# A change to a kernel

A Trainium2 kernel in raw Bass. Each change is traced through the code before it is run; then its result is given, and at the end why.

## The inputs

From the reference program:

~~~python
D_MODEL = 1024
BATCH = 1
SEQ = 512
DEPTH = 1
CHUNK = 64
EPS = 1e-6
A_HEADS = 8
A_KV_HEADS = 2
A_HEAD_DIM = 64
A_GROUP = A_HEADS // A_KV_HEADS
A_WINDOW = 128
A_WINDOW_CHUNKS = A_WINDOW // CHUNK
REL_BUCKETS = 32
REL_MAX_DIST = 128
B_HEADS = 4
B_KEY_DIM = 128
B_VAL_DIM = 128
B_CONV = 4
B_CONV_CH = 2 * B_HEADS * B_KEY_DIM + B_HEADS * B_VAL_DIM
MEM_LEN = 256
X_HEADS = 4
X_HEAD_DIM = 128
N_GROUPS = 4
EXPERTS_PER_GROUP = 8
N_EXPERTS = N_GROUPS * EXPERTS_PER_GROUP
TOP_K_IN_GROUP = 2
D_EXPERT = 256
IN_SIZES = (A_HEADS * A_HEAD_DIM, A_KV_HEADS * A_HEAD_DIM, A_KV_HEADS * A_HEAD_DIM,
            B_HEADS * B_KEY_DIM, B_HEADS * B_KEY_DIM, B_HEADS * B_VAL_DIM, B_HEADS * B_VAL_DIM,
            B_HEADS, B_HEADS, D_MODEL, D_MODEL)
IN_COLS = sum(IN_SIZES)
kernel_name = "hybrid_swa_gdn_hmoe_block"
~~~

The reference program's inputs, by name, type and shape:

~~~text
x: float32 [1, 512, 1024]
mem: float32 [1, 256, 1024]
rel_bias_table: float32 [32, 8]
norm_mix_g: float32 [1, 1024]
w_in: float32 [1, 1024, 4872]
a_sink: float32 [1, 8]
b_conv_w: float32 [1, 4, 1536]
b_A_log: float32 [1, 4]
b_dt_bias: float32 [1, 4]
b_norm_g: float32 [1, 128]
w_up_a: float32 [1, 512, 1024]
w_up_b: float32 [1, 512, 1024]
w_out: float32 [1, 1024, 1024]
norm_x_g: float32 [1, 1024]
norm_mem_g: float32 [1, 1024]
w_cq: float32 [1, 1024, 512]
w_ck: float32 [1, 1024, 512]
w_cv: float32 [1, 1024, 512]
w_co: float32 [1, 512, 1024]
norm_ffn_g: float32 [1, 1024]
w_group_router: float32 [1, 1024, 4]
b_group_router: float32 [1, 4]
w_expert_router: float32 [1, 1024, 32]
b_expert_router: float32 [1, 32]
w_exp_gate: float32 [1, 32, 1024, 256]
w_exp_up: float32 [1, 32, 1024, 256]
w_exp_down: float32 [1, 32, 256, 1024]
norm_final_g: float32 [1024]
~~~

## The kernel

This version passes the check below. Parts that the changes do not touch are left out, as marked.

~~~python
import itertools
from contextlib import ExitStack
import numpy as np
import concourse.bass as bass
from concourse import mybir
F32 = mybir.dt.float32
F32R = mybir.dt.float32r
I32 = mybir.dt.int32
ALU = mybir.AluOpType
ACT = mybir.ActivationFunctionType
AX = mybir.AxisListType.X
P = 128
T = 512
# ... lines 14 to 17 left out
A_HEADS, A_DIM, WIN = 8, 64, 64
A_KEYS = 3 * WIN
BIAS_W = 192
B_HEADS = 4
# ... lines 22 to 35 left out
BLOCK = 16
BANKS = 8
TURN = 32
# ... lines 39 to 49 left out
K_ID, K_INCL, K_STRICT, K_ONES, K_SEED, K_LEVEL = 0, 1, 2, 3, 4, 5
K_COLS = (K_LEVEL + 2) * P
K_BLOCK = K_COLS
# ... lines 53 to 61 left out
def constants():
# ... lines 63 to 68 left out
    for n, b in enumerate(LEVELS[:2]):
        blk = i // b
        m = ((blk[:, None] % 2 == 1) & (blk[None, :] == blk[:, None] - 1)).astype(np.float32)
        c[:, (K_LEVEL + n) * P:(K_LEVEL + n + 1) * P] = m
    column_of, row_of = 4 * (i[:, None] % 32 // 8) + i[None, :] // 32, i[None, :] % BLOCK
    c[:, K_SEED * P:(K_SEED + 1) * P] = column_of == row_of
    c[:, K_BLOCK:K_BLOCK + P // BLOCK] = i[:, None] // BLOCK == np.arange(P // BLOCK)
# ... lines 76 to 85 left out
    nf = np.maximum(n, 1).astype(np.float32)
    large = exact + (np.log(nf / exact).astype(np.float32) / np.float32(np.log(128 / exact)) * (nb - exact)).astype(np.int32)
    bucket = np.where(rel > 0, nb, 0) + np.where(n < exact, n, np.minimum(large, nb - 1))
    c[bucket, K_BUCKET + np.arange(BIAS_W - 1)] = 1.0
# ... lines 90 to 97 stand in the diff
        return 1
    return 2 if k in ("u", "S") else 0
def job_order():
    jobs = [("vec",)] + [("hT", "mix", t, q) for t in range(NT) for q in range(2)]
# ... lines 102 to 107 left out
            jobs.append(("ss", i // 10))
        if i in (7, 11):
            jobs.append(("st", i // 11))
    jobs += [("ab_k",), ("z", 1, 0), ("ab",), ("z", 1, 1), ("gcum",)]
# ... lines 112 to 118 stand in the diff
            for c in (a, b):
                out.append(("PX", c, n))
        for c in (a, b):
            out += [("ks", c), ("o1", c)] * (c > 0) + [("u", c)] + [("S", c)] * (c < NT - 1) + [("o2", c)]
        return out
    delta = chunk_pair(0, 1) + chunk_pair(2, 3)
    pieces = [("gp", f, kk) if kk < KD - 1 else ("ga", f) for f in range(8) for kk in range(KD)]
    for job in delta:
# ... lines 127 to 132 left out
    pt = [[("pt", t, g) for g in range(4 if t else 2)] for t in range(NT)]
    jobs += sc[0] + [("gb", 0)] + sc[1] + [("gb", 1), ("gb", 2)] + pt[0] + sc[2] + [("gb", 3), ("pv", 0)]
    jobs += pt[1] + sc[3] + [("gb", 4)] + [("ty", c) for c in range(NT)] + [("pv", 1)] + pt[2] + [("gb", 5), ("pv", 2), ("gb", 6), ("gb", 7)]
    jobs += pt[3] + [("hT", "mem", t, q) for t in range(NM) for q in range(2)] + [("pv", 3)]
# ... lines 137 to 140 left out
    turn = [[("hT", "x", t, q) for t in range(NT)] for q in range(2)]
    jobs += [("wp", 1, 0), ("wp", 1, 1), turn[0][0], ("wp", 1, 2), turn[0][1], ("wp", 1, 3), turn[0][2]]
    jobs += [("wo", 1, 0), turn[0][3], ("wo", 1, 1), turn[1][0], ("wo", 1, 2), turn[1][1], ("wo", 1, 3), turn[1][2]]
    jobs += [("ck", 0, 0), turn[1][3], ("ck", 0, 1), ("ck", 1, 0), ("cq", 0), ("cq", 1), ("ck", 1, 1)] + [("xs", t, 0) for t in range(NT)]
    jobs += [("cq", 2), ("xp", 0, 0), ("xp", 1, 0), ("cq", 3), ("xw", 0), ("xw", 1)]
    jobs += [("xs", 0, 1), ("xs", 1, 1), ("xp", 2, 0), ("xp", 3, 0), ("xs", 2, 1), ("xw", 2), ("xw", 3), ("xp", 0, 1), ("xp", 1, 1), ("xv", 0)]
    jobs += [("xs", 3, 1), ("xp", 2, 1), ("xv", 1), ("co", 0, 0), ("xv", 2), ("co", 1, 0), ("xp", 3, 1), ("co", 0, 1), ("xv", 3)]
    turn = [[("hT", "ffn", t, q) for q in range(2)] for t in range(NT)]
    jobs += [turn[0][0], ("co", 1, 1), turn[0][1], turn[1][0], ("co", 2, 0), turn[1][1], ("rt", 0), ("co", 2, 1), ("rt", 1), ("pos", 0)]
    jobs += turn[2] + [("co", 3, 0), ("pos", 1), ("rt", 2), ("hT", "ffn", 3, 0), ("co", 3, 1), ("ra", 3), ("kr", 0), ("hT", "ffn", 3, 1), ("pos", 2), ("kr", 1), ("rt", 3)]
    jobs += [("g0", 0), ("g0", 1), ("pos", 3), ("g0", 2), ("g0", 3), ("ls",), ("gt",), ("most",)]
    return jobs
PARTIAL = ("gp", "wp", "g0", "ra", "xw")
# ... lines 154 to 160 stand in the diff
def split(job):
    return job[0] in ("conv", "z", "ak", "aq", "gp", "ga", "gb", "ua", "ub", "wp", "wo", "cq", "co")
def low_in_place(c):
    return c[0] in ("ua", "ub") or c == ("wo", 0) or (c[0] == "w_in" and (c[1] < C_BQ or c[1] >= C_GA))
def emptied_by(job):
    if job == ("g0", NT - 1):
        return "act"
    if job[0] in PARTIAL or job[0] == "kr":
        return None
    if job in COPIED_BY_DVE:
        return "dve"
    return "act" if job[0] in ON_ACT or job[:2] == ("hT", "ffn") else "dve"
def chunks_of(job):
# ... lines 174 to 178 left out
    if k == "aq":
        return [("w_in", C_AQ + 128 * (job[1] // 2))]
    if k in ("ak", "av"):
        return [("w_in", C_AK)]
    if k in ("gp", "ga"):
        return [("w_in", C_GA + 256 * (job[1] // 2))]
    if k == "gb":
# ... lines 186 to 199 left out
def program(nc, x, mem, rel_bias_table, norm_mix_g, w_in, a_sink, b_conv_w, b_A_log, b_dt_bias, b_norm_g,
# ... lines 201 to 204 left out
    at = {job: n for n, job in enumerate(jobs)}
    nth = {}
    for who in ("act", "dve"):
        for n, job in enumerate(j for j in jobs if emptied_by(j) == who):
# ... lines 209 to 212 left out
    for job in jobs:
# ... lines 214 to 218 left out
    for job in jobs:
# ... lines 220 to 225 left out
    for job in jobs:
# ... lines 227 to 234 left out
    for n, job in enumerate((("kk", 0), ("PX", 0, 1), ("kk", 2), ("PX", 2, 1))):
# ... lines 236 to 243 left out
    for n, job in enumerate(jobs):
        gates, routes = at["G", 0] <= n <= at["ga", 7], n >= at["ra", LAST_TILE]
        if job[0] in ("gp", "ga"):
# ... lines 247 to 253 left out
        elif job[0] in LATE_BANKS:
# ... lines 255 to 258 left out
        if job[0] in ("wp", "xw", "ra"):
            unfinished.add(bank_index[job])
        elif job[0] in ("wo", "xv") or job == ("rt", LAST_TILE):
# ... lines 262 to 268 left out
    with ExitStack() as ctx:
        def sb(name, shape, dt=F32):
            return ctx.enter_context(nc.sbuf_tensor(name, shape, dt))
        def sem(name):
            return ctx.enter_context(nc.semaphore(name))
        bank = ctx.enter_context(nc.psum_tensor("bank", [P, BANKS, 512], F32))
        xres = sb("xres", [P, NT, D])
# ... lines 276 to 286 left out
        rt = sb("rt", [P, 1280])
# ... lines 288 to 304 left out
        qkv = cut(12 * T, "p (i t) -> p i t", i=12)
        gate_a = cut(8 * T, "p (i t) -> p i t", i=8)
        gate_b = qkv[:, 0:8, :]
        zs = cut(NT * T, "p (i h d) -> p i h d", i=NT, h=B_HEADS)
        aqT = cut(4 * T, "p (i t) -> p i t", i=4)
        yaT = aqT
        ybT = qkv[:, 8:12, :]
        akT = cut(T)
        av = cut(NT * P, "p (i t) -> p i t", i=NT)
        bias = rows[:, :, :].rearrange("p t d -> p (t d)")[:, 0:A_HEADS * A_KEYS].rearrange("p (h k) -> p h k", h=A_HEADS)
        o_flat = cut(2 * T)
        o_sb = [o_flat[:, T * c:T * c + T].rearrange("p (h l) -> p h l", h=B_HEADS) for c in range(2)]
# ... lines 317 to 319 left out
        work = {}
        work["a"] = cut(2 * T, "p (b h l) -> p b h l", b=2, h=B_HEADS)
        u_sb = cut(T, "p (h l) -> p h l", h=B_HEADS)
        state = cut(T, "p (h l) -> p h l", h=B_HEADS)
        xres_flat = xres[:, :, :].rearrange("p t d -> p (t d)")
        mem_rows = hT[:, 0:4, :].rearrange("p (m k) t -> p m (k t)", m=NM)
        for home, names in ((xres_flat, ("x", "at", "e", "bgk")),
                            (hT[:, :, :].rearrange("p k t -> p (k t)"), ("xt", "bv", "kd", "aqk"))):
            cut = cutter(home, KD * T)
            for name in names:
                work[name] = cut(2 * T, "p (b h l) -> p b h l", b=2, h=B_HEADS)
        work["p"] = work["e"]
# ... lines 332 to 337 stand in the diff
        diag = gate_a[:, 7, :].rearrange("p (t l) -> p t l", t=NT)
        conv_y, conv_th = gate_a[:, 0:2, :], gate_a[:, 2:4, :]
        conv_sq = [gate_a[:, 4, :], gate_a[:, 5, :]] + [aqT[:, n, :] for n in range(4)]
        ss_rows = [akT, av[:, :, :].rearrange("p i t -> p (i t)")]
        memT = arena[:, 10240:12288].rearrange("p (k m) -> p k m", k=KD)
# ... lines 343 to 359 left out
        gated = rt[:, 0:P]
        hid = gated
        gate_th = gated
        hidT = rt[:, P:2 * P]
# ... lines 364 to 369 left out
        a_log, dt_b = cut(B_HEADS), cut(B_HEADS)
# ... lines 371 to 376 left out
        (sp_m, sp_n, g_tok, beta, g_cum, g_last, gam, e_last, e_kd, s_bk, s_bgk, s_kd, s_bv, s_q) = th16
# ... lines 378 to 391 left out
        before = cut(160, "p (t e) -> p t e", t=NT + 1)
# ... lines 393 to 412 left out
        def const(k):
            return cst[:, k * P:(k + 1) * P]
        ident = const(K_ID)
        def over_heads(m):
            return m.rearrange("p (o l) -> p o l", o=1).to_broadcast([P, B_HEADS, P])
        def per_head(s, c, n=P):
            return s[:, 4 * c:4 * c + 4].rearrange("p (h o) -> p h o", o=1).to_broadcast([P, B_HEADS, n])
# ... lines 420 to 439 left out
        cleared = sem("cleared")
# ... lines 441 to 444 left out
        zth_ready, z_ready, zs_ready = sem("zth_ready"), sem("z_ready"), sem("zs_ready")
        ab_ready, ab_exp = sem("ab_ready"), sem("ab_exp")
        g_ready = sem("g_ready")
        cum_ready, cum_exp = sem("cum_ready"), sem("cum_exp")
# ... lines 449 to 455 stand in the diff
        sub_ready, p_exp, sum_ready, prob_ready = sem("sub_ready"), sem("p_exp"), sem("sum_ready"), sem("prob_ready")
        xmax_ready, xprob_ready = sem("xmax_ready"), sem("xprob_ready")
        merged_ready = sem("merged_ready")
        res_ready = sem("res_ready")
# ... lines 460 to 478 left out
        zero_out = sem("zero_out")
        own_made, own_turned, own_token_ready, own_summed = sem("own_made"), sem("own_turned"), sem("own_token_ready"), sem("own_summed")
        root_ready = sem("root_ready")
        step = {k: sem("step_" + k) for k in ("act", "dve", "pool")}
        def steps(eng, own):
# ... lines 484 to 487 left out
            def mark(ins, s=own):
                ins.then_inc(s, 1)
                count(s)
            def after(ins, s=own):
                ins.then_inc(s, 1)
                eng.wait_ge(s, count(s))
            def tell(s):
                eng.sem_inc(s, 1)
                count(s)
            return after, mark, tell, counted
        def job_done(eng, job):
            eng.wait_ge(done, at[job] + 1)
        def job_empty(eng, job):
            eng.wait_ge(emptied[emptied_by(job)], nth[job])
# ... lines 502 to 529 left out
        def half_bank(o, n):
            return o[:, 0:B_HEADS * P // 2].rearrange("p (h m b) -> p h m b", h=B_HEADS, b=LEVELS[n])
# ... lines 532 to 541 left out
        HALF = P // 2
# ... lines 543 to 584 left out
        def chunk_source(c, lo):
            kind, c0 = c
# ... lines 587 to 605 left out
        def _(sp):
# ... lines 607 to 613 left out
            for n, c in enumerate(chunks):
# ... lines 615 to 619 left out
                for v, j in itertools.product(range(2), range(2)) if interleaved(c) else []:
                    dst = chunk(c).rearrange("p (k j v c) -> p k j v c", j=2, v=2, c=HALF)[:, :, j, v, :]
                    src = w_in[0, :, c[1] + 256 * v + HALF * j:c[1] + 256 * v + HALF * j + HALF].rearrange("(k p) c -> p k c", p=P)
                    sp.dma_start(dst, src).then_inc(chunk_in[n % RING], 16)
                for lo in (0, HALF) if not interleaved(c) else []:
                    dst, src = chunk(c)[lo:lo + HALF, :].rearrange("p (k c) -> p k c", k=4 if c[0] in ("ua", "ub", "wo", "co") else 8), chunk_source(c, lo)
                    if n == 0:
                        dst, src = dst[:, 4:KD], src[:, 4:KD]
                    sp.dma_start(dst, src).then_inc(chunk_in[n % RING], 16)
                if n == RING - 1:
                    for dst, src in small:
                        sp.dma_start(dst, src).then_inc(small_in, 16)
                if n == RING + 1:
                    for dst, src in late:
                        sp.dma_start(dst, src).then_inc(late_in, 16)
# ... lines 635 to 680 left out
            with sp.If(most > CAP):
                sp.wait_ge(down_done, EXPERTS)
                sp.wait_ge(listed, 16 * 2 * NT)
                for r, e, n in rounds(sp):
                    sp.wait_ge(more_pe, n * 4 + 1)
                    for lo in (0, CAP):
                        sp.dma_start(y_all[lo:lo + CAP, :], slot_dest.rearrange("(s e) o -> s (e o)", e=EXPERTS)[bass.ds(r * CAP, CAP), :]).then_inc(more_idx_in, 16)
# ... lines 688 to 690 left out
            sp.dma_start(gain_out, norm_final_g.rearrange("(o d) -> o d", o=1).to_broadcast([P, D])).then_inc(gains_in, 16)
# ... lines 692 to 702 left out
        def _(pool):
# ... lines 704 to 726 left out
            for n in range(4):
                s = slice(n * CHUNK_W // 4, (n + 1) * CHUNK_W // 4)
                pool.wait_ge((lead_hi, w_hi)[n // 2], 1)
                after(pool.tensor_tensor(w_low[:, 0, s], lead[:, s], w_high[:, 0, s].bitcast(F32), ALU.subtract), w_lo if n == 3 else step["pool"])
            for t in range(NT):
                low_of_hT("mix", t)
            job_done(pool, ("hT", "mix", NT - 1, 1))
            for job in jobs:
# ... lines 735 to 750 left out
                for c in {("conv", 1): (0, 1), ("z", 1, 0): (0,), ("z", 1, 1): (1,)}.get(job, ()):
# ... lines 752 to 754 left out
                    gains = gain_b.rearrange("p (o l) -> p o l", o=1).to_broadcast([P, 2, P])
                    for t in range(2):
                        after(pool.tensor_tensor(z[:, t], z[:, t], gains, ALU.mult), zs_ready if t else step["pool"])
                if job == ("aq", 0):
                    job_done(pool, ("ak",))
                    after(pool.memset(pt_prev[0:HALF, :, :], 0.0), cleared)
                if k == "G":
# ... lines 762 to 768 stand in the diff
                if k == "xs":
                    _, t, hp = job
                    pool.wait_ge(xmax_ready, xsum_count[job])
                    pr, over = prob[t][:, 2 * hp:2 * hp + 2], xstat[:, 16 * t + 12 + 2 * hp:16 * t + 14 + 2 * hp]
                    after(pool.tensor_tensor(pr, pr, over.rearrange("p (h o) -> p h o", o=1).to_broadcast([P, 2, MEM]), ALU.mult), xprob_ready)
# ... lines 774 to 789 left out
                if k == "rt" and c == 0:
                    after(pool.memset(before[:, 0, :], 0.0))
                if k == "rt" and c != LAST_TILE - 1:
                    totals(c)
                if k == "rt" and c < NT - 1:
# ... lines 795 to 804 left out
            def column(table, rows_of, i, b):
                e = i * UNROLL + b
                return table[rows_of, e:e + 1] if isinstance(i, int) else table[rows_of, bass.ds(e, 1)]
            def gather(i, b):
                if not isinstance(i, int) or i * UNROLL + b >= DEEP:
                    pool.wait_ge(turned, i * UNROLL + (b + 1 - DEEP))
                pool.tensor_copy(idx[b][0:CAP, :], column(idx_all, slice(0, CAP), i, b)).then_inc(idx_set, 1)
# ... lines 812 to 821 left out
            def put(i, b):
                e1 = i * UNROLL + (b + 1)
                pool.tensor_copy(y_idx[b], column(y_all, slice(0, P), i, b)).then_inc(put_set, 1)
# ... lines 825 to 828 left out
            pool.wait_ge(zero_out, 16)
# ... lines 830 to 846 left out
            with pool.If(most > CAP):
# ... lines 848 to 852 left out
                for r, e, n in rounds(pool):
# ... lines 854 to 864 left out
                    pool.tensor_tensor(idx[0][0:CAP, :], y_idx[1][0:CAP, :], idx[1][0:CAP, :], ALU.subtract).then_inc(more_idx, 1)
# ... lines 866 to 874 left out
            for n in range(2):
                own, two = slice(14 + 2 * n, 16 + 2 * n), slice(2 * n, 2 * n + 2)
# ... lines 877 to 885 left out
        def _(pe):
# ... lines 887 to 908 left out
            def emit(job):
                k, o = job[0], bank_of(job)
                oh4 = o.rearrange("p (h l) -> p h l", h=4)
# ... lines 912 to 969 left out
                if job == ("z", 0, 0):
                    pe.wait_ge(w_hi, 1)
                    for t in range(2):
                        to, tok = o[:, 256 * t:256 * t + 256], slice(t * P, (t + 1) * P)
# ... lines 974 to 1001 left out
                if k == "sc":
                    _, t, g = job
                    if t == 0 and g == 0:
                        for need in (("aq", 3), ("ak",)):
                            job_empty(pe, need)
                    n = A_KEYS if t else P
                    first = t * P - WIN if t else 0
                    for i in range(2):
                        j = 2 * g + i
                        for v in range(2):
                            to = bank_of(("sc", t, g + 2 * v))
                            ins = sums(to[:, i * n:(i + 1) * n], [(aqT[HALF * v:HALF * v + HALF, j, t * P:(t + 1) * P],
                                                                  akT[HALF * v:HALF * v + HALF, first:first + n])])
# ... lines 1015 to 1017 left out
                if k == "pt":
                    _, t, g = job
                    pe.wait_ge(prob_ready, t + 1)
                    s, own = scores_of(t), WIN if t else 0
                    for i in range(4):
                        h = 4 * (g % 2) + i
                        if g < 2:
                            ins = pe.transpose(oh4[:, i], s[:, h, own:own + P], ident)
                        else:
                            ins = sums(oh4[HALF:P, i], [(s[:, h, 0:WIN], ident)])
                    return ins
                if k == "pv":
                    t = job[1]
                    job_empty(pe, ("pt", t, 3 if t else 1))
                    job_empty(pe, ("av",))
                    if t == 1:
                        pe.wait_ge(cleared, 4)
                    parts = [(t, pt_own)] + [(t - 1, pt_prev)] * (t > 0)
                    for n, (tile, probs) in enumerate(parts):
                        for v in range(2):
# ... lines 1038 to 1050 stand in the diff
                    for s, v in waits.get(k, []):
                        pe.wait_ge(s, v)
# ... lines 1053 to 1059 stand in the diff
                    if k == "PX":
                        job_empty(pe, ("P", c, job[2]))
                    if k in ("P", "PX") and LEVELS[job[2]] == HALF:
                        for h in range(B_HEADS):
                            if k == "P":
                                ins = sums(half_bank(o, job[2])[HALF:P, h], [(w["at"][0:HALF, h, HALF:P], w["x"][0:HALF, h, 0:HALF])])
                            else:
                                ins = sums(half_bank(o, job[2])[0:HALF, h], [(w["p"][HALF:P, h, 0:HALF], w["xt"][HALF:P, h, HALF:P])])
                        return ins
                    if k == "u" and c:
                        job_empty(pe, ("ks", c))
                    if k in ("o2", "S"):
                        job_empty(pe, ("u", c))
                    for h in range(B_HEADS):
                        pairs = {
                            "G": lambda: [(g_tok[:, 4 * c + h:4 * c + h + 1].to_broadcast([P, P]), const(K_INCL))],
                            "kk": lambda: [(qkv[:, 4 + h, tok], qkv[:, 4 + h, tok])],
                            "qk": lambda: [(qkv[:, 4 + h, tok], qkv[:, h, tok])],
                            "ks": lambda: [(qkv[:, 4 + h, tok], state[:, h])],
                            "P": lambda: [(w["at"][:, h], w["x"][:, h])],
                            "PX": lambda: [(w["p"][:, h], columns(w["xt"], job[2], True)[:, h])],
                            "u": lambda: [(w["xt"][:, h], w["bv"][:, h])],
                            "o1": lambda: [(qkv[:, h, tok], state[:, h])],
# ... lines 1083 to 1089 stand in the diff
                        else:
                            ins = sums(half_bank(o, job[2])[:, h] if k == "PX" else oh4[:, h], pairs[k]())
                    return ins
                if k in ("ua", "ub"):
                    f = job[1]
# ... lines 1095 to 1105 left out
                if k == "ck":
                    job_empty(pe, ("hT", "mem", NM - 1, 1))
                    i = job[2]
                    return sums(o[:, 0:MEM], [(wide(c0)[:, kk, P * i:P * i + P], memT[:, kk, :]) for kk in range(KD)])
                if k == "cv":
                    job_empty(pe, ("hT", "mem", NM - 1, 1))
# ... lines 1112 to 1114 left out
                if k == "cq":
# ... lines 1116 to 1120 left out
                if k == "xs":
# ... lines 1122 to 1210 left out
            def turn(b, s):
# ... lines 1212 to 1235 left out
            def expert(i, b, turn_next, turn_last=False):
# ... lines 1237 to 1243 left out
                pe.transpose(hidT_bank, hid, ident).then_inc(hidT_done, 1)
# ... lines 1245 to 1272 left out
            with pe.If(most > CAP):
                pe.sem_inc(more_pe, 1)
                pe.wait_ge(y_sb, EXPERTS + 2)
                for r, e, n in rounds(pe):
# ... lines 1277 to 1282 left out
                    pe.transpose(hidT_bank, hid, ident).then_inc(more_pe, 1)
# ... lines 1284 to 1303 left out
        def _(act):
            after, _, tell, _ = steps(act, step["act"])
            def copy(o, i, s, scale=1.0):
                after(nc.scalar.activation(o, i, ACT.Copy, scale=scale), s)
            for dst, src in first:
                act.dma_start(dst, src).then_inc(first_in, 16)
# ... lines 1310 to 1320 left out
            def norm_rows(phase, tiles, source):
                base = NORM_TILES[phase]
                for t in range(tiles):
                    dst = rows[:, t % 2, :] if phase != "mem" else o_flat
# ... lines 1325 to 1344 left out
            for n, job in enumerate(jobs):
                k, o = job[0], bank_of(job)
                oh4 = o.rearrange("p (h l) -> p h l", h=4)
# ... lines 1348 to 1359 left out
                if k == "bias":
                    act.wait_ge(biasf_ready, 1)
                    act.dma_start(bias_rows, bias_f[0:A_HEADS, :].rearrange("p (o c) -> p o c", o=1).to_broadcast([A_HEADS, WIN, BIAS_W])).then_inc(bias_out, 16)
                if job == ("conv", 8):
                    act.wait_ge(bias_out, 16)
                    act.wait_ge(cleared, 2)
                    for lo in (0, WIN):
                        src = bass.AP(tensor=bias_rows.tensor, offset=bias_rows.offset + WIN - 1,
                                      ap=[[BIAS_W - 1, WIN], [WIN * BIAS_W, A_HEADS], [1, 2 * WIN]])
                        act.dma_start(bias[lo:lo + WIN, :, lo:lo + 2 * WIN], src).then_inc(bias_in, 16)
                if job == ("conv", 9):
                    act.wait_ge(cleared, 3)
                    none = xres[:, NT - 1, :].rearrange("p (o d) -> p o d", o=1).to_broadcast([P, 8, D])
                    act.dma_start(y_half.rearrange("(p r h) c -> p r (h c)", r=8, h=2), none).then_inc(zero_out, 16)
# ... lines 1374 to 1399 left out
                if k == "aq":
                    copy(aqT[:, c, :], o, e)
                if k == "ak":
                    copy(akT, o, e)
                if k == "av":
                    copy(av[:, :, :], oh4, e)
                if k in ("ga", "gb"):
                    if k == "ga" and c == 0:
                        act.wait_ge(silu_ready, 12)
                        job_done(act, ("ss", 1))
                    after(nc.scalar.activation((gate_a if k == "ga" else gate_b)[:, c, :], o, ACT.Tanh, scale=0.5), e)
# ... lines 1411 to 1418 left out
                if k == "pt":
                    g = c
                    if g < 2:
                        copy(pt_own[:, 4 * g:4 * g + 4, :], oh4, e)
                    else:
                        copy(pt_prev[HALF:P, 4 * (g - 2):4 * (g - 2) + 4, :], oh4[HALF:P], e)
                if k == "pv":
                    copy(yaT[:, :, c * P:(c + 1) * P], oh4, e)
# ... lines 1427 to 1441 stand in the diff
                        n = 4 * c + h
                        copy(work["kd"][:, c % 2, h], oh4[:, h], kside_ready if h == 3 else step["act"], scale=s_kd[:, n:n + 1])
                    tell(e)
                if k == "tv":
                    for h in range(B_HEADS):
# ... lines 1447 to 1452 stand in the diff
                    copy(ybT[:, :, c * P:(c + 1) * P], oh4, e)
                if job in (("gb", 6), ("cv", 0)):
                    n, y, need = (0, yaT, ("pv", NT - 1)) if k == "cv" else (1, ybT, ("ty", NT - 1))
                    job_empty(act, need)
                    if n == 0:
                        job_done(act, ("hT", "mem", NM - 1, 1))
                    copy(y_hi[:, 4 * n:4 * n + 4, :], y, h_hi_ready["y"])
                if k == "ua":
                    act.wait_ge(merged_ready, c + 1)
                    copy(h_hi[:, c, :], gate_a[:, c, :], h_hi_ready["m"])
                if job == ("gb", 5):
# ... lines 1464 to 1472 left out
                if k == "cq":
                    copy(cqT[:, c, :], o, e, scale=float(P) ** -0.5)
                if k == "xs":
# ... lines 1476 to 1480 left out
                    for i in range(2):
                        h, so = 2 * hp + i, 16 * t
                        n = NORM_TILES["x"] + t
                        ins = nc.scalar.activation(prob[t][:, h, :], o[:, MEM * i:MEM * i + MEM], ACT.Exp, bias=xstat[:, so + 4 + h:so + 5 + h],
                                                   scale=rstd[:, n:n + 1], accum_out=xstat[:, so + 8 + h:so + 9 + h])
# ... lines 1486 to 1522 left out
            def act_experts(i, count):
                for b in range(count):
                    e1, y = i * UNROLL + b + 1, b % DEEP
                    act.wait_ge(gu_done, e1)
                    nc.scalar.activation(gate_th, bank[:, 1, 0:P], ACT.Tanh, scale=0.5).then_inc(gth_ready, 1)
# ... lines 1528 to 1542 left out
            with act.If(most > CAP):
# ... lines 1544 to 1546 left out
                for r, e, n in rounds(act):
                    act.wait_ge(more_pe, n * 4 + 3)
                    nc.scalar.activation(gate_th, bank[:, 1, 0:P], ACT.Tanh, scale=0.5).then_inc(more_gth, 1)
# ... lines 1550 to 1559 left out
        def _(dve):
            after, mark, tell, counted = steps(dve, step["dve"])
            tt, ts, stt = nc.vector.tensor_tensor, nc.vector.tensor_scalar, nc.vector.scalar_tensor_tensor
# ... lines 1563 to 1576 left out
            for t, count in ((0, 1), (1, 1), (2, 2)):
# ... lines 1578 to 1580 left out
                for tile in range(t, t + count):
                    after(ts(diag[:, tile], ident, rstd[:, tile:tile + 1], None, ALU.mult), diag_ready)
            gain_slots = gain_e.rearrange("p (k o) -> p k o", o=1).to_broadcast([P, KD, CAP])
            first_gain_slots = gcol["ffn"].rearrange("p (k o) -> p k o", o=1).to_broadcast([P, KD, CAP])
# ... lines 1585 to 1589 left out
            def silu(i):
                dve.wait_ge(th_ready, i + 1)
                after(stt(out=qkv[:, i, :], in0=conv_th[:, i % 2, :], scalar=1.0, in1=conv_y[:, i % 2, :], op0=ALU.add, op1=ALU.mult), silu_ready)
            def low_of_hT(phase, t):
                dve.wait_ge(h_hi_ready[phase], 2 * t + 1)
                s = (slice(0, P), slice(0, 4), slice(t * P, (t + 1) * P))
                after(tt(h_lo[s], hT[s], h_hi[s].bitcast(F32), ALU.subtract), h_lo_ready[phase])
                if phase == "x" and t >= X_POOL:
                    dve.wait_ge(h_hi_ready[phase], 2 * t + 2)
                    s = (slice(0, P), slice(4, KD), slice(t * P, (t + 1) * P))
                    after(tt(h_lo[s], hT[s], h_hi[s].bitcast(F32), ALU.subtract), h_lo_ready[phase])
            def choose_experts(c):
# ... lines 1602 to 1605 left out
                after(ts(oh[0][:, c, :], iota, sel_e[:, c, 0:1], None, ALU.is_equal))
                after(stt(out=oh[2][:, c, :], in0=iota, scalar=sel_e[:, c, 1:2], in1=oh[0][:, c, :], op0=ALU.is_equal, op1=ALU.add), oh_ready)
                after(ts(oh[1][:, c, :], iota, sel_e[:, c, 1:2], None, ALU.is_equal), oh_ready)
            def invert_blocks(pair):
                after(nc.vector.tensor_copy(solved.rearrange("p k u r -> p (k u r)"), const(K_SEED)))
# ... lines 1611 to 1620 stand in the diff
                by_system = inverse.rearrange("p (s q k) -> p k q s", s=2 * B_HEADS, q=4)
                after(nc.vector.transpose(by_system, solved.rearrange("p k u r -> p (k u r)")))
                per_chunk = inverse.rearrange("p (b h o m) -> p b h o m", b=2, h=B_HEADS, o=1)
                own = cst[:, K_BLOCK:K_BLOCK + P // BLOCK].rearrange("p (o i n) -> p o i n", o=1, n=1).to_broadcast([P, B_HEADS, P // BLOCK, BLOCK])
                for b in range(2):
                    blocks = work["x"][:, b].rearrange("p h (i m) -> p h i m", m=BLOCK)
                    after(tt(blocks, per_chunk[:, b].to_broadcast([P, B_HEADS, P // BLOCK, BLOCK]), own, ALU.mult), x0_ready)
                for b in range(2):
                    after(nc.vector.transpose(work["xt"][:, b].rearrange("p h l -> p (h l)"), work["x"][:, b].rearrange("p h l -> p (h l)")))
            for job in jobs:
                k, o, c = job[0], bank_of(job), job[-1]
                oh4 = o.rearrange("p (h l) -> p h l", h=4)
# ... lines 1633 to 1638 left out
                if job == ("gb", 1):
                    job_empty(dve, ("o2", NT - 1))
# ... lines 1641 to 1646 left out
                if job in (("gb", 1), ("gb", 3)):
                    for ch, h in itertools.product((0, 1) if job[1] == 1 else (2, 3), range(B_HEADS)):
                        n = 4 * ch + h
                        ins = stt(out=zs[:, ch, h], in0=o_sb[ch][:, h], scalar=o_scale[:, n:n + 1], in1=zs[:, ch, h], op0=ALU.mult, op1=ALU.mult)
                        mark(ins) if h < 3 else after(ins, y_ready)
                if mine and k != "rt":
# ... lines 1653 to 1659 left out
                if k == "hT" and mine:
                    _, phase, t, q = job
                    dst = (memT if phase == "mem" else hT)[:, 4 * q:4 * q + 4, t * P:(t + 1) * P]
# ... lines 1663 to 1711 left out
                if k == "gcum":
# ... lines 1713 to 1723 left out
                    after(tt(s_bk, beta, rk16, ALU.mult))
                    after(tt(s_bgk, s_bk, gam, ALU.mult))
                    after(tt(s_kd, rk16, e_kd, ALU.mult))
                    after(ts(s_bv, beta, 0.5, None, ALU.mult), coef_ready)
                if k == "sc":
# ... lines 1729 to 1734 left out
                    after(stt(out=s[:, h0:h0 + 2, :], in0=o[:, 0:2 * n].rearrange("p (h k) -> p h k", h=2), scalar=float(A_DIM) ** -0.5,
                             in1=bias[:, h0:h0 + 2, b0:b0 + n], op0=ALU.mult, op1=ALU.add), e)
                    if g == 3:
# ... lines 1738 to 1742 left out
                        after(tt(stat[:, 0:8], sink, stat[:, 0:8], ALU.subtract), sub_ready)
                if k == "G":
                    b = c % 2
                    dve.wait_ge(coef_ready, 1)
                    for h in range(B_HEADS):
                        ins = ts(work["e"][:, b, h], oh4[:, h], g_cum[:, 4 * c + h:4 * c + h + 1], 0.0, ALU.subtract, ALU.min)
# ... lines 1749 to 1755 stand in the diff
                        mark(ins) if h < 3 else after(ins, ap_ready if k == "kk" else aqk_ready)
# ... lines 1757 to 1774 stand in the diff
                    else:
                        w = columns(xt, job[2], True)
                        after(tt(w, w, half_bank(o, job[2]), ALU.subtract))
                        if width < TURN:
                            after(nc.vector.transpose(x.rearrange("p h l -> p (h l)"), xt.rearrange("p h l -> p (h l)")), e)
                        else:
                            for lo in (0, HALF):
                                even, odd = slice(lo, lo + TURN), slice(lo + TURN, lo + HALF)
                                after(nc.vector.transpose(x[odd, :, even], xt[even, :, odd]), e if lo else step["dve"])
                if k == "ks":
                    dve.wait_ge(v_ready, c + 1)
                    for h in range(B_HEADS):
                        v = work["bv"][:, c % 2, h]
                        ins = stt(out=v, in0=oh4[:, h], scalar=s_bgk[:, 4 * c + h:4 * c + h + 1], in1=v, op0=ALU.mult, op1=ALU.subtract)
                        mark(ins) if h < 3 else after(ins, e)
                if k == "o1":
                    if c == 2:
                        dve.wait_ge(zero_out, 16)
                    after(tt(o_sb[c], oh4, per_head(gam, c), ALU.mult), o1_ready)
                    tell(e)
                if k == "o2":
                    job_done(dve, job)
                    if c == 0:
                        after(nc.vector.tensor_copy(o_sb[0], oh4), o_raw)
                    else:
                        after(tt(o_sb[c], o_sb[c], oh4, ALU.add), o_raw)
                if k == "S":
                    if c == 0:
                        after(nc.vector.tensor_copy(state[:, :, :], oh4), state_ready)
                    else:
                        after(tt(state[:, :, :], state[:, :, :], per_head(e_last, c), ALU.mult))
                        after(tt(state[:, :, :], state[:, :, :], oh4, ALU.add), state_ready)
# ... lines 1807 to 1818 left out
                if k == "wo":
# ... lines 1820 to 1822 left out
                    xs = xres[:, t, 512 * n:512 * n + 512]
# ... lines 1824 to 1854 left out
                if k == "co":
                    _, t, n = job
                    xs = xres[:, t, 512 * n:512 * n + 512]
# ... lines 1858 to 1921 left out
            def dve_experts(i, count):
                for b in range(count):
# ... lines 1924 to 1930 left out
                    nc.vector.scalar_tensor_tensor(out=gated, in0=gate_th, scalar=1.0, in1=bank[:, 1, 0:P], op0=ALU.add, op1=ALU.mult).then_inc(step["dve"], 1)
                    dve.wait_ge(step["dve"], e1 + counted[step["dve"].name])
# ... lines 1933 to 1993 left out
~~~

## The check

Each version is built for the chip and then run in the instruction-level simulator with its race detector on. The run must end, and the outputs must be finite and agree with the reference within bounds. A version can fail by a data race, a semaphore race, a deadlock, NaN or inf, wrong values, a read of memory that it has not written, or a refusal by the build. The simulator fills memory that was never written with NaN and refuses most reads of bytes that still belong to an earlier tile.

## Change 1, to the kernel above

~~~diff
--- before.py
+++ after.py
@@ -90,8 +90,8 @@
     return c, dest.astype(np.int32), np.full((P, SLOTS // P), PAD_DEST, np.int32)
 def pieces_after(job):
     k = job[0]
-    if k in ("kk", "tv") and job[1] % 2:
-        return 3 if k == "kk" else 14
+    if k == "tv" and job[1] % 2:
+        return 18
     if k in ("P", "PX") and job[1] % 2:
         return 1
     if k == "o1":
@@ -112,7 +112,7 @@
     jobs += [("ak",), ("av",)] + [("aq", j) for j in range(4)]
     def chunk_pair(a, b):
         out = []
-        for kind in ("G", "kk", "tA", "qk", "tk", "tAT", "tv"):
+        for kind in ("G", "kk", "qk", "tk", "tv"):
             out += [(kind, a), (kind, b)]
         for n in range(len(LEVELS)):
             out += [("P", a, n), ("P", b, n)]
@@ -154,7 +154,7 @@
 LATE_BANKS = {"g0": 0, "gt": 0, "ls": 3, "most": 4, "kr": 6}
 EXP_AT = {("sc", 0, 3): 0, ("sc", 1, 3): 1, ("sc", 3, 0): 2, ("pt", 2, 3): 3}
 SOFTMAX_AT = {("gb", 1): 0, ("sc", 2, 0): 1, ("sc", 3, 0): 2, ("gb", 5): 3}
-ON_ACT = {"o2", "tAT", "tk", "tv", "u", "ty", "ga", "gb", "pt", "pv", "aq", "ak", "av", "cq", "xs", "xp"}
+ON_ACT = {"o2", "tk", "tv", "u", "ty", "ga", "gb", "pt", "pv", "aq", "ak", "av", "cq", "xs", "xp"}
 COPIED_BY_DVE = (("xp", 2, 0), ("xp", 3, 0))
 LAST_TILE = NT - 1
 X_POOL = 2
@@ -332,6 +332,7 @@
         cut = cutter(rows[:, :, :].rearrange("p t d -> p (t d)"), 2 * D, A_HEADS * A_KEYS)
         diagonal, inverse, solved = cut(2 * TURN * B_HEADS), cut(P), cut(P, "p (k u r) -> p k u r", k=4, u=2)
         product = inverse.rearrange("p (k u r) -> p k u r", k=4, u=2)
+        scaled_mask, system_scale = [work["a"], work["bgk"]], rt[:, 960:992]
         turned_rows = hT[:, :, :].rearrange("p k t -> p (k t)")[:, 0:2 * (32 * BLOCK + BLOCK)]
         o_sb += [work["bgk"][:, b] for b in range(2)]
         ab_part = gate_a[:, 6, :]
@@ -449,7 +450,7 @@
         coef_ready = sem("coef_ready")
         diff_ready, dec_exp, dec_ready = sem("diff_ready"), sem("dec_exp"), sem("dec_ready")
         ap_ready = sem("ap_ready")
-        a_ready = sem("a_ready")
+        mask_ready = sem("mask_ready")
         diagonal_ready, x0_ready = sem("diagonal_ready"), sem("x0_ready")
         aqk_ready, kside_ready, v_ready = sem("aqk_ready"), sem("kside_ready"), sem("v_ready")
         o1_ready, o_raw, y_ready, state_ready = sem("o1_ready"), sem("o_raw"), sem("y_ready"), sem("state_ready")
@@ -762,7 +763,7 @@
                     b = c % 2
                     pool.wait_ge(dec_exp, c + 1)
                     if c >= 2:
-                        job_done(pool, ("tAT", c - 2))
+                        job_empty(pool, ("P", c - 2, 0))
                     after(pool.tensor_tensor(work["a"][:, b], work["e"][:, b], over_heads(const(K_STRICT)), ALU.mult), dec_ready)
                     for own in range(2) if b else ():
                         after(pool.tensor_tensor(work["e"][:, own], work["e"][:, own], over_heads(const(K_INCL)), ALU.mult), dec_ready)
@@ -1038,13 +1039,13 @@
                             ins = pe.matmul(o[HALF * v:HALF * v + HALF, :], av[:, tile, HALF * v:HALF * v + HALF], probs[:, 4 * v:4 * v + 4, :],
                                             start=(n == 0), stop=(n == len(parts) - 1))
                     return ins
-                if k in ("G", "kk", "qk", "tA", "tk", "tAT", "tv", "ks", "u", "o1", "o2", "S", "ty", "P", "PX"):
+                if k in ("G", "kk", "qk", "tk", "tv", "ks", "u", "o1", "o2", "S", "ty", "P", "PX"):
                     c, b = job[1], job[1] % 2
                     tok = slice(c * P, (c + 1) * P)
                     w = {n: v[:, b] for n, v in work.items()}
                     waits = {
                         "kk": [(silu_ready, 12)], "qk": [(silu_ready, 12)], "tk": [(silu_ready, 12)], "tv": [(silu_ready, 12)],
-                        "tA": [(ap_ready, c + 1)], "tAT": [(a_ready, c + 1)], "ks": [(state_ready, c)],
+                        "ks": [(state_ready, c)],
                         "o2": [(aqk_ready, c + 1)], "ty": [(y_ready, c + 1)],
                         "u": [(v_ready, c + 1)], "S": [(kside_ready, c + 1)],
                     }
@@ -1053,7 +1054,6 @@
                     if k == "u":
                         job_empty(pe, ("PX", c, len(LEVELS) - 1))
                     if k == "P" and job[2] == 0:
-                        job_empty(pe, ("tAT", c))
                         pe.wait_ge(x0_ready, c + 1)
                     if k == "P" and job[2] > 0:
                         job_empty(pe, ("PX", c, job[2] - 1))
@@ -1083,7 +1083,7 @@
                             "o2": lambda: [(w["aqk"][:, h], u_sb[:, h])],
                             "S": lambda: [(w["kd"][:, h], u_sb[:, h])],
                         }
-                        turn = {"tA": lambda: w["x"][:, h], "tAT": lambda: w["a"][:, h], "tk": lambda: qkv[:, 4 + h, tok],
+                        turn = {"tk": lambda: qkv[:, 4 + h, tok],
                                 "tv": lambda: qkv[:, 8 + h, tok], "ty": lambda: zs[:, c, h]}
                         if k in turn:
                             ins = pe.transpose(oh4[:, h], turn[k](), ident)
@@ -1427,15 +1427,13 @@
                 if k == "G":
                     act.wait_ge(diff_ready, c + 1)
                     after(nc.scalar.activation(work["e"][:, c % 2], work["e"][:, c % 2], ACT.Exp), dec_exp)
-                if k == "tA":
-                    act.wait_ge(a_ready, c + 1)
+                if k == "kk":
+                    act.wait_ge(ap_ready, c + 1)
                     b = c % 2
                     by_column = diagonal.rearrange("p (m s) -> p s m", s=2 * B_HEADS)[:, B_HEADS * b:B_HEADS * b + B_HEADS]
                     for lo in range(0, P, TURN):
                         own = slice(lo, lo + TURN)
-                        copy(by_column[own], work["a"][own, b, :, own], diagonal_ready if lo == P - TURN else step["act"])
-                if k == "tAT":
-                    copy(work["at"][:, c % 2], oh4, e)
+                        copy(by_column[own], work["at"][own, b, :, own], diagonal_ready if lo == P - TURN else step["act"])
                 if k == "tk":
                     act.wait_ge(coef_ready, 1)
                     for h in range(B_HEADS):
@@ -1447,6 +1445,15 @@
                         n = 4 * c + h
                         copy(work["bv"][:, c % 2, h], oh4[:, h], v_ready if h == 3 else step["act"], scale=s_bv[:, n:n + 1])
                     tell(e)
+                    for level in range(2) if c % 2 else ():
+                        if (c, level) == (1, 1):
+                            act.wait_ge(zero_out, 16)
+                        for own in (c - 1, c):
+                            if c > 1:
+                                job_empty(act, ("P", own - 2, level))
+                            for h in range(B_HEADS):
+                                n = 4 * own + h
+                                copy(scaled_mask[level][:, own % 2, h], const(K_LEVEL + level), mask_ready if h == 3 else step["act"], scale=s_bk[:, n:n + 1])
                 if k == "u":
                     copy(u_sb[:, :, :], oh4, e, scale=-1.0 if c else 1.0)
                 if k == "ty":
@@ -1611,10 +1618,15 @@
                 dve.wait_ge(diagonal_ready, 2 * pair + 2)
                 four_times = diagonal.rearrange("p (m o s) -> p m o s", o=1, s=2 * B_HEADS).to_broadcast([P, 2 * BLOCK, 4, 2 * B_HEADS])
                 after(nc.vector.transpose(turned_rows[:, 0:4 * 256], four_times))
+                scales = s_bk[:, 8 * pair:8 * pair + 8].rearrange("p (o s) -> p o s", o=1).to_broadcast([P, 4, 2 * B_HEADS])
+                after(nc.vector.transpose(system_scale, scales))
+                in_systems = turned_rows.rearrange("p (u c) -> p u c", u=2)[:, :, 0:TURN * BLOCK].rearrange("p u (j i) -> p u j i", i=TURN)[:, :, :, 0:BLOCK]
+                by_row_scale = system_scale.rearrange("p (u j o) -> p u j o", u=2, o=1).to_broadcast([P, 2, BLOCK, BLOCK])
+                after(tt(in_systems, in_systems, by_row_scale, ALU.mult))
                 own_block = turned_rows.rearrange("p (o u c) -> p o u c", o=1, u=2)
                 for j in range(BLOCK - 1):
                     n = BLOCK - 1 - j
-                    column = own_block[:, :, :, 33 * j + 1:33 * j + 1 + n].to_broadcast([P, 4, 2, n])
+                    column = own_block[:, :, :, 33 * j + TURN:33 * j + TURN * n + 1:TURN].to_broadcast([P, 4, 2, n])
                     below, under = product[:, :, :, j + 1:BLOCK], solved[:, :, :, j + 1:BLOCK]
                     after(tt(below, column, solved[:, :, :, j:j + 1].to_broadcast([P, 4, 2, n]), ALU.mult))
                     after(tt(under, under, below, ALU.subtract))
@@ -1749,7 +1761,7 @@
                         mark(ins) if h < 3 else after(ins, diff_ready)
                     tell(e)
                 if k in ("kk", "qk"):
-                    b, dst, dec = c % 2, *(("x", "a") if k == "kk" else ("aqk", "e"))
+                    b, dst, dec = c % 2, *(("at", "a") if k == "kk" else ("aqk", "e"))
                     dve.wait_ge(dec_ready, 4 * (c // 2) + b + (1 if k == "kk" else 3))
                     for h in range(B_HEADS):
                         ins = stt(out=work[dst][:, b, h], in0=oh4[:, h], scalar=rk16[:, 4 * c + h:4 * c + h + 1], in1=work[dec][:, b, h], op0=ALU.mult, op1=ALU.mult)
@@ -1757,18 +1769,14 @@
                     tell(e)
                     if k == "qk" and b:
                         invert_blocks(c // 2)
-                if k == "tA":
-                    for h in range(B_HEADS):
-                        ins = stt(out=work["a"][:, c % 2, h], in0=oh4[:, h], scalar=s_bk[:, 4 * c + h:4 * c + h + 1], in1=ident, op0=ALU.mult, op1=ALU.subtract)
-                        mark(ins) if h < 3 else after(ins, a_ready)
-                    tell(e)
                 if k in ("P", "PX"):
                     b, width = job[1] % 2, LEVELS[job[2]]
                     x, xt = work["x"][:, b], work["xt"][:, b]
                     if k == "P" and width == HALF:
-                        after(nc.vector.tensor_copy(work["p"][HALF:P, b, :, 0:HALF], half_bank(o, job[2])[HALF:P, :, 0]), e)
+                        after(tt(work["p"][HALF:P, b, :, 0:HALF], half_bank(o, job[2])[HALF:P, :, 0], per_head(s_bk, job[1], HALF)[HALF:P], ALU.mult), e)
                     elif k == "P":
-                        after(tt(work["p"][:, b], oh4, over_heads(const(K_LEVEL + job[2])), ALU.mult), e)
+                        dve.wait_ge(mask_ready, 4 * (job[1] // 2) + 2 * job[2] + b + 1)
+                        after(tt(work["p"][:, b], oh4, scaled_mask[job[2]][:, b], ALU.mult), e)
                     elif width == HALF:
                         w = columns(xt, job[2], True)[0:HALF]
                         after(tt(w, w, half_bank(o, job[2])[0:HALF], ALU.subtract), e)
~~~

### Trace

1. Hunks in order.
   - `pieces_after`: `kk` loses its 3, odd `tv` gets 18.
   - `chunk_pair`: `tA` and `tAT` go.
   - `ON_ACT` loses `tAT`.
   - New names: `scaled_mask` over `work["a"]` and `work["bgk"]`, `system_scale` over `rt[:, 960:992]`.
   - `a_ready` becomes `mask_ready`.
   - Pool's reuse wait on `work["a"]` moves to `job_empty ("P", c - 2, 0)`.
   - PE loses both turns and one wait before `P`.
   - ACT fills `diagonal` at `kk` from `work["at"]`, and writes scaled masks after odd `tv`.
   - `invert_blocks` gains a scale transpose, an in-place multiply and a strided column.
   - DVE `kk` writes `at`; `P` multiplies by `scaled_mask` or `s_bk`.

2. Does the algebra survive? Before, `a` = s_bk (per row) times x transposed, minus `ident`, and `at` was its transpose, so the P product was s_bk·(xᵀ·x0) minus x0. The level masks drop the identity part. Now `at` holds the unscaled x, and `matmul(at, x)` gives xᵀ·x0, whose output partition is the row. `scaled_mask` is the mask times `s_bk[:, n:n+1]` per partition, n = 4·own + h. For HALF, `per_head(s_bk, job[1], HALF)[HALF:P]` is [64,4,64], matching `half_bank(...)[HALF:P, :, 0]`, also [64,4,64]. There is one PSUM input, and the partitions start at 64 throughout. The values agree.

3. Is the inverse addressed correctly? `by_column` now has partition = column j and m = row i. The transpose of `four_times` works in 32×32 blocks of (o, s) for one m, so the entry sits at 32·i + j. Column j below the diagonal begins at 32(j+1)+j = 33j+32 with step 32. For j = 0, n = 15 the slice is 32:481:32, fifteen items; for j = 7, n = 8 it is 263:488:32, eight; for j = 14, n = 1 it is 494:495:32, one. The second block has base 528 = 16·32+16, which is m = 16, r = 16. Its largest address is 528+480 = 1008, inside the 1024 columns written. The addressing closes.

4. Row scale: `scales` is [P,4,8] over `s_bk[:, 8*pair:...]`; transposed, partition o·8+s and column r hold s_bk of row r, system s = 4b+h. Splitting 32 into u, j gives row 16u+j, matching `in_systems`. That view reaches 528+480+15 = 1023, so `bv` from 1024 is untouched. The multiply has three free dims, as the existing `tt(below, ...)` does. `after` waits for each result, as the Trainium skill's vector engine page requires for a dependent read on the same engine. The sign stays positive before `subtract`.

5. Is `at` ordered? DVE kk(c) ends on `ap_ready`, and DVE waits on it. ACT waits `ap_ready, c + 1` before copying to `diagonal`. PE lost `job_empty(pe, ("tAT", c))`, but `x0_ready` is raised by DVE after kk, covering the write. kk(2) overwrites `at[:,0]` only after DVE emptied P(0,2) and after `diagonal_ready` 2 in invert_blocks(0). Could ACT overwrite `diagonal` for chunk 2 too early? Its `ap_ready` 3 comes after invert_blocks(0) on DVE. `x` needs no kk write: the blocks product in `invert_blocks` covers all [4, 8, 16] columns.

6. `work["a"]` as mask: ACT at tv(1) has already waited `ap_ready` 2, so both kk reads are over. DVE waits 4·pair + 2·level + b + 1: 1, 2, 3, 4 for pair 0 and 5 to 8 for pair 1. ACT raises them in the order level 0 chunk c−1, chunk c, then level 1. Pool at G(2) waits P(0,0) empty, and that DVE read itself waited for ACT's write. In pair 1, ACT waits P(0,·) and P(1,·), and `ap_ready` 4 covers the new kk reads.

7. `work["bgk"]` is xres columns 3072 to 4095, the source `none` of the `zero_out` DMA. ACT waits `zero_out, 16` at (1,1), before its first write there. That DMA is issued by ACT itself at conv 9, earlier, so no cycle forms. `o_sb[2]` and `o_sb[3]` share this memory: DVE writes them at o1(2) and o1(3), after P(2,1) and P(3,1) on the same engine, each evacuated with `after`.

8. Could a wait cycle? DVE at qk(1) needs `diagonal_ready` 2, from ACT kk(1), which needs only DVE kk(1). DVE at P(0,0) needs ACT after tv(1). Pool at G(2) needs P(0,0), all earlier in the job list. No loop appears.

9. Removed waits: `a_ready` at `tA` also told ACT that DVE had passed the previous pair. `ap_ready` 3 tells it the same, since DVE finished all its jobs of the previous pair, S(0) and S(1) among them, before kk(2). Constants: ACT's read of `const(K_LEVEL + level)` follows `ap_ready`, behind Pool's read of K_STRICT from the same tensor; the load itself is in left-out lines.

10. Piece count: before, 6+28+12+3+8+6 = 63 of 64; now 36+12+3+8+6 = 65. The consuming lines (127 to 132) are left out. The old total left one over, so the list need not match exactly; slicing tolerates one excess, and a bare pop would not. With slicing, ("ga", 7) falls after u(3) instead of after the delta jobs. The bank table derives from `at["ga", 7]`, in lines left out.

11. `rt[:, 960:992]`: it lies inside the 1280 columns. Shown users are columns 0 to 255; others are cut in left-out lines. The transpose writes it before the multiply reads it.

12. Weighing: no printed line yields a fault. The riskiest new access is ACT's level 1 write into `work["bgk"]`, closed by `act.wait_ge(zero_out, 16)` for pair 0 and by `job_empty(act, ("P", own - 2, level))` for pair 1. The residue is the unseen `rt` range and the piece loop. The forecast is a pass.

Verdict before the run: it passes the check (chance of passing: 80 in 100).

### Result

The version passed the check. It also gave the right result on a Trainium2 chip.

## Why change 1 passed

A near version failed with a data race:

~~~text
RaceCondition: Single-core race (core 0)
WRITE(xres) without proper synchronization with prior op READ(xres) that updates zero_out to 16, but this WRITE only waited on zero_out >= 0. The prior op is SDMA packets on HWDGE queue of Activation (qActDynamicHW) engines 0,1,2,3,4,5,6,7,8,9,10,11,12,13,14,15 (#9 on engine 0).
Prior Instruction I-6522 : ACT DMACopy wait:S[cleared]>=3 out=[dt.float32@y_half_set:[[1024, 1024], [1, 1], [1, 1024]]] in=[dt.float32@xres_set+3072:[[4096, 128], [0, 8], [1, 1024]]] queue=qActDynamicHW mode=Copy oob_is_err=True cce_op=AluOpType.bypass single_packet=False ant_dge_precooked=False  update:S[zero_out]+=16
[cut]
~~~

From that version to this one:

~~~diff
--- before.py
+++ after.py
@@ -1447,4 +1447,6 @@
                     tell(e)
                     for level in range(2) if c % 2 else ():
+                        if (c, level) == (1, 1):
+                            act.wait_ge(zero_out, 16)
                         for own in (c - 1, c):
                             if c > 1:
~~~

The easiest place to break is the new level 1 mask. `scaled_mask` puts it in `work["bgk"]`, the last 1024 columns of `xres`. The slice `none = xres[:, NT - 1, :]` covers the same bytes and is the source of the DMA that ACT starts at `("conv", 9)`.

Issuing that DMA on ACT's queue does not mean it has finished reading. The rule, from the DMA skill page, is that only the full increment of 16 shows completion. The line `act.wait_ge(zero_out, 16)` at `(c, level) == (1, 1)` therefore stands before the first mask write into those bytes.

The near version differs only by that wait. Its message names I-6522, a read of `xres_set+3072` that raises `zero_out` by 16, and an `xres` write that waited for 0. The writing instruction is cut off; likely it is ACT's level 1 copy. Among the printed lines, the first writer of these bytes after the DMA used to be DVE at `o1` of chunk 2, behind `dve.wait_ge(zero_out, 16)`; that wait comes too late for the new copy.

Later reuse is ordered too: ACT waits `job_empty(act, ("P", own - 2, level))`, and DVE writes `o_sb[2]` and `o_sb[3]` only after its own reads at `P`.

The trace in hindsight. The forecast was right. Step 7 decided it: it found `work["bgk"]` under the DMA's source and the `zero_out` wait before the first write, the spot the near version broke.

Step 3 is false at "Its largest address is 528+480 = 1008". The last item of column j lies at 480 + j, so j = 14 gives 494 and the largest address is 528 + 494 = 1022. That is still below the 1024 columns written, so the step's conclusion stands.

Steps 10 and 11 rested on left-out lines: the loop that spends the 65 counted pieces on 64, and the other users of `rt`. Step 9 left the load of the constants to such lines as well. The pass and the correct chip result show that none of these broke the run.

To carry over. When a change moves new data into a buffer that shares bytes with a DMA's source, find the first new compute writer and check that its engine is ordered behind that DMA's full semaphore increment, for example by its own wait or by a wait on a later signal of an engine that has waited for it; a wait on a later writer, or issue from the same engine, does not cover it.
